# Staging of the first two FFN weight tiles: per-piece hi/lo split kept for the gate tile only, up tile split whole

A Trainium2 kernel in raw Bass, reviewed for correctness before it was run.

## The reference

~~~python
import jax, jax.numpy as jnp
from jax import lax
import numpy as np
D_MODEL = 1024
BATCH = 1
SEQ = 256
DEPTH = 2
N_MIXERS = 2
N_HEADS = 16
HEAD_DIM = D_MODEL // N_HEADS
MOBA_BLOCK = 256
MOBA_TOPK = 3
Q_CHUNK = 128
POOL_WINDOWS = (2, 4, 8, 16)
N_POOL_GROUPS = len(POOL_WINDOWS)
POOL_GROUP_DIM = D_MODEL // N_POOL_GROUPS
D_FF = ((8 * D_MODEL // 3 + 127) // 128) * 128
N_ATTN_LAYERS = (DEPTH + N_MIXERS - 1) // N_MIXERS
N_POOL_LAYERS = DEPTH // N_MIXERS
EPS = 1e-6
NEG = -1e30
kernel_name = "hybrid_moba_pool_macaron"
def rmsnorm(x, g):
    xf = x.astype(jnp.float32)
    y = xf * lax.rsqrt(jnp.mean(xf * xf, axis=-1, keepdims=True) + EPS)
    return (y * g.astype(jnp.float32)).astype(x.dtype)
def swiglu(h, w_gate, w_up, w_down):
    return (jax.nn.silu(h @ w_gate) * (h @ w_up)) @ w_down
def alibi_slopes(n_heads):
    return jnp.exp2(-8.0 * jnp.arange(1, n_heads + 1, dtype=jnp.float32) / n_heads)
def moba_attention(h, w_qkv, w_o):
    B, S, D = h.shape
    H, dh, BS = N_HEADS, HEAD_DIM, MOBA_BLOCK
    qkv = h @ w_qkv
    q, k, v = jnp.split(qkv, 3, axis=-1)
    q = q.reshape(B, S, H, dh).astype(jnp.float32) * (dh ** -0.5)
    k = k.reshape(B, S, H, dh).astype(jnp.float32)
    v = v.reshape(B, S, H, dh).astype(jnp.float32)
    nb = -(-S // BS)
    pad = nb * BS - S
    k_pad = jnp.pad(k, ((0, 0), (0, pad), (0, 0), (0, 0)))
    v_pad = jnp.pad(v, ((0, 0), (0, pad), (0, 0), (0, 0)))
    k_blk = k_pad.reshape(B, nb, BS, H, dh).transpose(0, 3, 1, 2, 4)
    v_blk = v_pad.reshape(B, nb, BS, H, dh).transpose(0, 3, 1, 2, 4)
    k_mean = jnp.mean(k_blk, axis=3)
    slopes = alibi_slopes(H)
    n_sel = min(MOBA_TOPK, nb)
    b_ix = jnp.arange(B)[:, None, None, None]
    h_ix = jnp.arange(H)[None, None, :, None]
    def chunk(ci):
        t0 = ci * Q_CHUNK
        qc = lax.dynamic_slice_in_dim(q, t0, Q_CHUNK, axis=1)
        tpos = t0 + jnp.arange(Q_CHUNK, dtype=jnp.int32)
        j = t0 // BS
        gate = jnp.einsum('bchd,bhnd->bchn', qc, k_mean)
        gate = jnp.where(jnp.arange(nb) < j, gate, NEG)
        _, sel = lax.top_k(gate, n_sel)
        valid = jnp.arange(n_sel) < j
        kg = k_blk[b_ix, h_ix, sel]
        vg = v_blk[b_ix, h_ix, sel]
        kpos_sel = sel[..., None] * BS + jnp.arange(BS, dtype=jnp.int32)
        dist_sel = (tpos[None, :, None, None, None] - kpos_sel).astype(jnp.float32)
        s_sel = jnp.einsum('bchd,bchksd->bchks', qc, kg)
        s_sel = s_sel - slopes[None, None, :, None, None] * dist_sel
        s_sel = jnp.where(valid[None, None, None, :, None], s_sel, NEG)
        k_own = lax.dynamic_slice_in_dim(k_pad, j * BS, BS, axis=1)
        v_own = lax.dynamic_slice_in_dim(v_pad, j * BS, BS, axis=1)
        kpos_own = j * BS + jnp.arange(BS, dtype=jnp.int32)
        dist_own = tpos[:, None] - kpos_own[None, :]
        s_own = jnp.einsum('bchd,bshd->bchs', qc, k_own)
        s_own = s_own - slopes[None, None, :, None] * dist_own.astype(jnp.float32)[None, :, None, :]
        s_own = jnp.where((dist_own >= 0)[None, :, None, :], s_own, NEG)
        scores = jnp.concatenate([s_sel.reshape(B, Q_CHUNK, H, n_sel * BS), s_own], axis=-1)
        p = jax.nn.softmax(scores, axis=-1)
        p_sel = p[..., :n_sel * BS].reshape(B, Q_CHUNK, H, n_sel, BS)
        o = (jnp.einsum('bchks,bchksd->bchd', p_sel, vg)
             + jnp.einsum('bchs,bshd->bchd', p[..., n_sel * BS:], v_own))
        return o
    outs = lax.map(chunk, jnp.arange(S // Q_CHUNK, dtype=jnp.int32))
    o = outs.transpose(1, 0, 2, 3, 4).reshape(B, S, D).astype(h.dtype)
    return o @ w_o
def pool_mixer(h, w_pool, scale):
    B, S, D = h.shape
    G = POOL_GROUP_DIM
    hf = h.astype(jnp.float32)
    csum = jnp.concatenate([jnp.zeros((B, 1, D), jnp.float32), lax.cumsum(hf, axis=1)], axis=1)
    t = jnp.arange(S, dtype=jnp.int32)
    groups = []
    for g, w in enumerate(POOL_WINDOWS):
        c = csum[:, :, g * G:(g + 1) * G]
        lo = jnp.maximum(t + 1 - w, 0)
        win_sum = c[:, 1:] - c[:, lo]
        cnt = jnp.minimum(t + 1, w).astype(jnp.float32)
        groups.append(win_sum / cnt[None, :, None] - hf[:, :, g * G:(g + 1) * G])
    y = jnp.stack(groups, axis=2).astype(h.dtype)
    y = jnp.einsum('bsgc,gce->bsge', y, w_pool).reshape(B, S, D)
    return y * scale
def setup_inputs(seed: int = 0) -> dict:
    key = jax.random.key(seed)
    ks = jax.random.split(key, 11)
    f32 = jnp.float32
    x = jax.random.normal(ks[0], (BATCH, SEQ, D_MODEL), f32)
    ln_gains = 1.0 + 0.02 * jax.random.normal(ks[1], (DEPTH, 3, D_MODEL), f32)
    ffn_w_gate = jax.random.normal(ks[2], (DEPTH, 2, D_MODEL, D_FF), f32) * D_MODEL ** -0.5
    ffn_w_up = jax.random.normal(ks[3], (DEPTH, 2, D_MODEL, D_FF), f32) * D_MODEL ** -0.5
    ffn_w_down = jax.random.normal(ks[4], (DEPTH, 2, D_FF, D_MODEL), f32) * D_FF ** -0.5
    attn_w_qkv = jax.random.normal(ks[5], (N_ATTN_LAYERS, D_MODEL, 3 * D_MODEL), f32) * D_MODEL ** -0.5
    attn_w_o = jax.random.normal(ks[6], (N_ATTN_LAYERS, D_MODEL, D_MODEL), f32) * D_MODEL ** -0.5
    pool_w = jax.random.normal(ks[7], (N_POOL_LAYERS, N_POOL_GROUPS, POOL_GROUP_DIM, POOL_GROUP_DIM), f32) * POOL_GROUP_DIM ** -0.5
    pool_scale = 1.0 + 0.1 * jax.random.normal(ks[8], (N_POOL_LAYERS, D_MODEL), f32)
    final_gain = 1.0 + 0.02 * jax.random.normal(ks[9], (D_MODEL,), f32)
    return {"x": x, "ln_gains": ln_gains, "ffn_w_gate": ffn_w_gate, "ffn_w_up": ffn_w_up,
            "ffn_w_down": ffn_w_down, "attn_w_qkv": attn_w_qkv, "attn_w_o": attn_w_o,
            "pool_w": pool_w, "pool_scale": pool_scale, "final_gain": final_gain}
def reference(x, ln_gains, ffn_w_gate, ffn_w_up, ffn_w_down, attn_w_qkv, attn_w_o, pool_w, pool_scale, final_gain):
    for i in range(DEPTH):
        h = rmsnorm(x, ln_gains[i, 0])
        x = x + 0.5 * swiglu(h, ffn_w_gate[i, 0], ffn_w_up[i, 0], ffn_w_down[i, 0])
        h = rmsnorm(x, ln_gains[i, 1])
        m = i // N_MIXERS
        if i % N_MIXERS == 0:
            x = x + moba_attention(h, attn_w_qkv[m], attn_w_o[m])
        else:
            x = x + pool_mixer(h, pool_w[m], pool_scale[m])
        h = rmsnorm(x, ln_gains[i, 2])
        x = x + 0.5 * swiglu(h, ffn_w_gate[i, 1], ffn_w_up[i, 1], ffn_w_down[i, 1])
    return rmsnorm(x, final_gain)
_drawn_inputs = setup_inputs
def setup_inputs(seed=0):
    import zlib
    import numpy as np
    out = dict(_drawn_inputs(seed))
    spreads = {}
    factors = {}
    for name, (base, spread) in spreads.items():
        noise = np.random.default_rng([zlib.crc32(name.encode()), seed]).standard_normal(out[name].shape)
        drawn = base * np.exp(spread * noise) if base else spread * noise
        out[name] = __import__('jax').numpy.asarray(drawn.astype(out[name].dtype))
    for name, factor in factors.items():
        out[name] = (out[name] * factor).astype(out[name].dtype)
    return out
~~~

## The kernel before

This version passed the check below.

Parts that the change does not touch are left out, as marked.

~~~python
from contextlib import ExitStack
import concourse.bass as bass
from concourse import mybir
def build_trunk(nc, x_in, ln_gains, w_gate, w_up, w_down, w_qkv, w_o, pool_w, pool_scale, final_gain, out):
    f32 = mybir.dt.float32
    f32r = mybir.dt.float32r
    ALU = mybir.AluOpType
    ACT = mybir.ActivationFunctionType
    AX = mybir.AxisListType
    P = 128
    SEQ, D = x_in.shape[1], x_in.shape[2]
    F = w_gate.shape[3]
    DC = D // P
    TT = SEQ // P
    DB = DC // 2
    GW = 256
    GM = GW // P
    GROUPS = F // GW
    HD = 64
    HEADS = D // HD
    QH = GW // HD
    QUADS = HEADS // QH
    WINDOWS = (2, 4, 8, 16)
    NPG = len(WINDOWS)
    EPS = 1e-6
    NEG = -1e30
    ROWS = DC * GW
    RAW = 3
    SPL = 6
    BODY = 6
    assert GROUPS % 2 == 1 and F % GW == 0 and SEQ == 2 * P and GM * D == ROWS and SPL == BODY and BODY % RAW == 0
    PAIRS = (GROUPS - 1) // 2
    FFN_TILES = 3 * GROUPS
    ATT_TILES = 4 * QUADS
    COUNTS = 3 + 3 * NPG
    CONSTS = COUNTS + 1 + 5 + NPG * 3 * TT
# ... lines 37 to 40 left out
    TILES = FFN3 + FFN_TILES
    ctx = ExitStack()
    with ctx:
        def sb(name, shape, dt=f32):
            return ctx.enter_context(nc.sbuf_tensor(name, shape, dt))
        def sem(name):
            return ctx.enter_context(nc.semaphore(name))
# ... lines 48 to 73 left out
        SC = 3 * P
# ... lines 75 to 85 left out
        psum = ctx.enter_context(nc.psum_tensor("psum", [P, 8, 512], f32))
        def bank(b):
            return psum[:, b, :]
        def acc_bank(b):
            return psum[:, b, :].rearrange("p (m t) -> p m t", m=2)
        def y_acc(d):
# ... lines 92 to 154 left out
        GAIN_COL = [0, DC, 2 * DC, 3 * DC, 4 * DC, 5 * DC, 7 * DC]
        POOL_SCALE_COL = 6 * DC
# ... lines 157 to 166 left out
        def _(sp):
# ... lines 168 to 171 left out
            def load(n, dst_shape, src, i=0):
                sp.wait_ge(lo_split, n + 1 + BODY * i)
                dst = raw[:, n % RAW, :]
                sp.dma_start(dst_shape(dst), src).then_inc(raw_loaded[n % RAW], 16)
            def cols(dst):
                return dst.rearrange("p (k f) -> p k f", k=DC)
            def rows(dst):
                return dst.rearrange("p (m d) -> p m d", m=GM)
            def ffn(n0, layer, side):
                g, u, dn = gate_v[layer, side], up_v[layer, side], down_v[layer, side]
                if n0 == FFN0:
                    for c in range(DB):
                        pair = slice(2 * c, 2 * c + 2)
                        sp.dma_start(cols(raw[:, 0, :])[:, pair, :], g[:, pair, 0:GW]) \
                          .then_inc(piece_loaded[c] if c < DB - 1 else raw_loaded[0], 16)
                else:
                    load(n0, cols, g[:, :, 0:GW])
                load(n0 + 1, cols, u[:, :, 0:GW])
                with loop(sp, PAIRS) as i:
                    for e in range(2):
                        j = 2 * i + (e + 1)
                        load(n0 + 2 + 3 * e, cols, g[:, :, bass.ds(j * GW, GW)], i)
                        load(n0 + 3 + 3 * e, cols, u[:, :, bass.ds(j * GW, GW)], i)
                        load(n0 + 4 + 3 * e, rows, w_down[layer, side, bass.ds((j - 1) * GW, GW), :]
                             .rearrange("(m p) d -> p m d", p=P), i)
                load(n0 + FFN_TILES - 1, rows, dn[:, GROUPS - 1])
            ffn(FFN0, 0, 0)
            for j in range(QUADS):
                for s in range(3):
                    load(ATT0 + 3 * j + s, cols, qkv_v[0][:, :, s * D + j * GW:s * D + (j + 1) * GW])
            for j in range(QUADS):
                load(ATT0 + 3 * QUADS + j, rows, wo_v[0][:, j])
# ... lines 204 to 214 left out
        def _(pool):
# ... lines 216 to 224 left out
            def late_consts():
# ... lines 226 to 232 left out
                for b, base in enumerate((0, P, 0)):
# ... lines 234 to 236 left out
                    if base == 0:
                        step(pool.affine_select(out=blk, in_=blk, compare_op=ALU.is_ge, fill=-NEG * 1e4,
                                                base=0, pattern=[[-1, P]], channel_multiplier=1))
                pool.wait_ge(x_done, DB)
                for g, w in enumerate(WINDOWS):
                    for st in range(TT):
# ... lines 243 to 247 left out
                        step(pool.tensor_tensor(b[:, st * P:(st + 1) * P], b[:, st * P:(st + 1) * P],
                                                ident[:, :], ALU.subtract))
            late_consts()
            assert built[0] == CONSTS
        def gate_tile(j):
            return 3 * j - 1 if j else 0
        def up_tile(j):
            return 3 * j if j else 1
        def down_tile(j):
            return 3 * j + 4 if j < GROUPS - 1 else FFN_TILES - 1
        def used(n, i=0):
            return SPL + n + 1 + BODY * i
        @block.tensor
        def _(pe):
            pe.sem_inc(tile_used, SPL)
            def weights(n, i=0):
                pe.wait_ge(lo_split, RAW + n + 1 + BODY * i)
            def passes(out, hi, lo, rhi, rlo, start, stop):
                nc.tensor.matmul(out, hi, rhi, start=start, stop=False, skip_group_check=True)
                nc.tensor.matmul(out, hi, rlo, start=False, stop=False, skip_group_check=True)
                return nc.tensor.matmul(out, lo, rhi, start=False, stop=stop, skip_group_check=True)
            def statistics(norm):
                pe.wait_ge(sq_sum_done, norm + 1)
                if norm not in (4, 6):
                    nc.tensor.matmul(psum[:, 4, 0:SEQ], ones[:, :], sq_sum[:, :], start=True, stop=True)
                for t in range(TT):
                    last = nc.tensor.matmul(psum[:, 4, SEQ + t:SEQ + t + 1], sq_sum[:, t * P:(t + 1) * P],
                                            ones[:, 0:1], start=True, stop=True)
                last.then_inc(stats_done, 1)
            def column_product(n, b, norm=None, stats_norm=None):
                hi, lo = col_tile(w_hi, n), col_tile(w_lo, n)
                for k in range(DC):
                    if norm is not None:
                        pe.wait_ge(xg_lo_done, norm * DC + k + 1)
                    if n < FFN0 + 2 and k % 2 == 0:
                        if k < DC - 2:
                            pe.wait_ge(piece_lo, (n - FFN0) * (DB - 1) + k // 2 + 1)
                        else:
                            pe.wait_ge(lo_split, RAW + n + 1)
                    if stats_norm is not None and k == DC // 2:
                        statistics(stats_norm)
                    for m in range(GM):
                        cols = slice(m * P, (m + 1) * P)
                        last = passes(acc_bank(b)[:, m, :], hi[:, k, cols], lo[:, k, cols],
                                      xg_hi[:, k, :], xg_lo[:, k, :], start=(k == 0 and m == 0), stop=(k == DC - 1))
                last.then_inc(tile_used, 1)
            def row_product(n, src_hi, src_lo, first=False, final=False, halfway=None):
                hi, lo = row_tile(w_hi, n), row_tile(w_lo, n)
                for d in range(DC):
                    if halfway and d == DC // 2:
                        halfway()
                    for m in range(GM):
                        cols = slice(d * P, (d + 1) * P)
                        last = passes(y_acc(d), hi[:, m, cols], lo[:, m, cols], src_hi[:, m, :], src_lo[:, m, :],
                                      start=(first and m == 0 and d % 2 == 0), stop=(final and m == GM - 1))
                    if final and d % 2 and d < DC - 1:
                        last.then_inc(y_done, 1)
                last.then_inc(tile_used, 1)
            def ffn(n0, index, norm):
                g0 = index * GROUPS
                def gate_up(j, i=0, static=False):
                    b = 2 * ((g0 + j) % 2)
                    n = n0 + gate_tile(j)
                    if n != FFN0:
                        weights(n, i)
                    if g0 + j >= 2:
                        pe.wait_ge(gate_scaled, g0 + j - 1 + 2 * i)
                    column_product(n, b, norm if static else None)
                    n = n0 + up_tile(j)
                    if n != FFN0 + 1:
                        weights(n, i)
                    if g0 + j >= 2:
                        pe.wait_ge(up_scaled, g0 + j - 1 + 2 * i)
                    column_product(n, b + 1, stats_norm=norm if static else None)
                def down(j, i=0, first=False, final=False):
                    n = n0 + down_tile(j)
                    weights(n, i)
                    pe.wait_ge(h_lo_done, g0 + j + 1 + 2 * i)
                    hb = (g0 + j) % 2
                    row_product(n, h_hi[:, hb], h_lo[:, hb], first, final)
                gate_up(0, static=True)
                gate_up(1)
                down(0, first=True)
                gate_up(2)
                down(1)
                with loop(pe, PAIRS - 1) as i:
                    gate_up(3, i)
                    down(2, i)
                    gate_up(4, i)
# ... lines 337 to 341 left out
            for d in range(DC):
                if d % (DC // 2) == 0:
                    pe.wait_ge(x_loaded[d // (DC // 2)], 16)
                for t in range(TT):
                    last = nc.tensor.transpose(y_acc(d)[:, t * P:(t + 1) * P], x_tok[:, t, d * P:(d + 1) * P],
                                               ident[:, :])
                if d % 2 and d < DC - 1:
                    last.then_inc(y_done, 1)
            last.then_inc(xT_last, 1)
            pe.wait_ge(consts_built, 3)
            pe.wait_ge(gains_done, 1)
            ffn(FFN0, 0, 0)
            def qkv_tile(j, s, norm=None, stats_norm=None):
                n = ATT0 + 3 * j + s
                weights(n)
                if j:
                    pe.wait_ge(qkv_scaled, 3 * (j - 1) + s + 1)
                elif s == 0:
                    pe.wait_ge(up_scaled, GROUPS)
                if s < 2:
                    column_product(n, s, norm, stats_norm)
                    return
                hi, lo = col_tile(w_hi, n), col_tile(w_lo, n)
                for t in range(TT):
                    toks = slice(t * P, (t + 1) * P)
                    for k in range(DC):
                        out = psum[:, 2, t * GW:(t + 1) * GW]
                        nc.tensor.matmul(out, xg_hi[:, k, toks], hi[:, k, :], start=(k == 0), stop=False,
                                         skip_group_check=True)
# ... lines 371 to 375 left out
            def out_tile(j, halfway=None):
                n = ATT0 + 3 * QUADS + j
                weights(n)
                pe.wait_ge(o_lo_done, max(j + 1, QUADS - 1))
                chunks = slice(GM * j, GM * (j + 1))
                row_product(n, o_hi[:, chunks, :], o_lo[:, chunks, :], first=(j == 0), final=(j == QUADS - 1),
                            halfway=halfway)
            def head_rows(hh):
                return slice(HD * (hh % 2), HD * (hh % 2) + HD)
            def scores(j, half):
                heads = (2 * half, 2 * half + 1)
                if half == 0:
                    pe.wait_ge(qkv_scaled, 3 * j + 2)
                for hh in heads:
                    H = QH * j + hh
                    if H >= QH:
                        pe.wait_ge(probT_copied, H - QH + 1)
                    if j == QUADS - 1 and hh == 3:
                        pe.wait_ge(probT_copied, H - 3 + 1)
                for q, keys, cols in ((slice(0, P), slice(0, P), slice(0, P)),
                                      (slice(P, SEQ), slice(0, SEQ), slice(P, SC))):
                    for hh in heads:
                        last = nc.tensor.matmul(bank(head_bank(j, hh))[:, cols], q_sb[head_rows(hh), j % 2, half, q],
# ... lines 399 to 401 left out
            def transposes(j, half):
                for hh in (2 * half, 2 * half + 1):
                    H = QH * j + hh
# ... lines 405 to 410 left out
            def values(j, half):
# ... lines 412 to 417 left out
                for t, toks, cols in ((0, slice(0, SEQ), slice(0, SEQ)), (1, slice(P, SEQ), slice(SEQ, SC))):
                    for hh in heads:
                        last = nc.tensor.matmul(acc_bank(o_bank(j))[head_rows(hh), half, toks],
                                                v_sb[:, j % 2, t, hh * HD:(hh + 1) * HD],
                                                probT[:, hh % 2, cols], start=(t == 0), stop=(t == 1),
# ... lines 423 to 427 left out
            for j in range(QUADS):
                def between(s):
                    if j < QUADS - 1:
                        qkv_tile(j + 1, s)
                    else:
                        out_tile(s)
                scores(j, 0)
# ... lines 435 to 440 left out
                if j < QUADS - 1:
                    between(2)
                    values(j, 1)
                else:
                    out_tile(2, halfway=lambda: values(j, 1))
            out_tile(QUADS - 1)
            ffn(FFN1, 1, 2)
            ffn(FFN2, 2, 3)
            weights(POOL0)
            pe.wait_ge(up_scaled, 3 * GROUPS)
            whi = w_hi[:, POOL0 % SPL, :].rearrange("p (g m e) -> p g m e", g=NPG, m=GM)
            wlo = w_lo[:, POOL0 % SPL, :].rearrange("p (g m e) -> p g m e", g=NPG, m=GM)
            for g in range(NPG):
                pe.wait_ge(xg_lo_done, 4 * DC + GM * (g + 1))
                for t in range(TT):
                    toks = slice(t * P, (t + 1) * P)
                    for m in range(GM):
                        k = GM * g + m
                        out = psum[:, g, t * GW:(t + 1) * GW]
                        nc.tensor.matmul(out, xg_hi[:, k, toks], whi[:, g, m, :], start=(m == 0), stop=False,
                                         skip_group_check=True)
# ... lines 462 to 468 left out
            for d in range(DC):
# ... lines 470 to 475 left out
                last = nc.tensor.matmul(y_acc(d)[:, P:SEQ], pool_u[:, g, 1, m * P:(m + 1) * P], band[:, g, 1, P:SEQ],
                                        start=False, stop=True, skip_group_check=True)
                if d % 2 and d < DC - 1:
                    last.then_inc(y_done, 1)
            last.then_inc(pooled, 1)
# ... lines 481 to 489 left out
        def early_tiles(j, half):
            if j == 0:
                return (ATT0 + 6, ATT0 + 7) if half else (ATT0 + 5,)
            return (ATT0 + 6 + 3 * j + half,)
        def wait_pair(eng, norm, c):
            if c < DB - 1:
                eng.wait_ge(y_done, norm * (DB - 1) + c + 1)
            elif norm == 0:
                eng.wait_ge(xT_last, 1)
            elif norm == 5:
                eng.wait_ge(pooled, 1)
            else:
                eng.wait_ge(tile_used, used({1: ATT0, 2: FFN1, 3: FFN2, 4: POOL0, 6: TILES}[norm] - 1))
        @block.scalar
        def _(act):
            def split_hi(n, i=0):
                if n >= TILES:
                    return
                act.wait_ge(raw_loaded[n % RAW], 16 * (n // RAW + 1) + 16 * (BODY // RAW) * i)
                act.wait_ge(tile_used, n + 1 + BODY * i)
                nc.scalar.activation(w_hi[:, n % SPL, :], raw[:, n % RAW, :], ACT.Copy).then_inc(hi_split, 1)
            def piece_to_hi(n, c):
                piece = slice(2 * c * GW, (2 * c + 2) * GW)
                nc.scalar.activation(w_hi[:, n, piece], raw[:, n, piece],
                                     ACT.Copy).then_inc(piece_hi if c < DB - 1 else hi_split, 1)
            def round_x(norm):
                for c in range(DB):
                    act.wait_ge(x_done, norm * DB + c + 1)
                    for d in (2 * c, 2 * c + 1):
                        nc.scalar.activation(xg_hi[:, d, :], x[:, d, :], ACT.Copy,
                                             scale=gain(norm, d)).then_inc(xg_hi_done, 1)
                    if norm == 0:
                        act.wait_ge(piece_loaded[c] if c < DB - 1 else raw_loaded[0], 16)
                        piece_to_hi(0, c)
                    else:
                        square_x(c)
            def square_x(c):
                pair = slice(2 * c, 2 * c + 2)
                nc.scalar.activation(sq[:, pair, :], x[:, pair, :], ACT.Square).then_inc(sq_done, 1)
            def boundary(norm, n0):
                if norm:
                    if norm != 5:
                        split_hi(n0 + 1)
                    round_x(norm)
                else:
                    round_x(norm)
                    act.wait_ge(raw_loaded[1], 16)
                    for c in range(DB):
                        piece_to_hi(1, c)
                    for c in range(DB):
                        square_x(c)
                split_hi(n0 + 2)
                split_hi(n0 + 3)
                root(norm)
            def root(norm, r=rstd):
                act.wait_ge(inv_mean_done, norm + 1)
                nc.scalar.activation(r[:, :], r[:, :], ACT.Sqrt).then_inc(root_done, 1)
            def ffn(n0, index):
                g0 = index * GROUPS
                def step(j, i=0):
                    n = n0 + 3 * j + 3
                    if 0 < j < GROUPS - 1:
                        split_hi(n, i)
                    act.wait_ge(gate_scaled, g0 + j + 1 + 2 * i)
                    nc.scalar.activation(s_sb, g_sb, ACT.Silu).then_inc(silu_done, 1)
                    if j < GROUPS - 1:
                        split_hi(n + 1, i)
                    act.wait_ge(h_done, g0 + j + 1 + 2 * i)
                    nc.scalar.activation(h_hi[:, (g0 + j) % 2], h_sb, ACT.Copy).then_inc(h_hi_done, 1)
                    split_hi(n + 2 if j < GROUPS - 1 else n, i)
                    if j == GROUPS - 1 and n == POOL0:
                        split_hi(FFN3)
                step(0)
                with loop(act, PAIRS - 1) as i:
                    step(1, i)
                    step(2, i)
# ... lines 566 to 568 left out
            nrows = norms.shape[0]
            act.dma_start(gains_rows[0:nrows, :], norms).then_inc(consts_loaded, 16)
            act.dma_start(gains_rows[nrows:nrows + DC, :],
                          pool_scale[0].rearrange("(c p) -> c p", p=P)).then_inc(consts_loaded, 16)
            act.dma_start(gains_rows[nrows + DC:nrows + 2 * DC, :],
                          final_gain.rearrange("(c p) -> c p", p=P)).then_inc(consts_loaded, 16)
            nc.scalar.memzero(row_sum[:, 0, 0:1]).then_inc(warm, 1)
            act.wait_ge(warm, 1)
            nc.scalar.activation(row_sum[:, 0, 1:2], row_sum[:, 0, 0:1], ACT.Square)
            act.wait_ge(gains_done, 1)
            boundary(0, FFN0)
            ffn(FFN0, 0)
            boundary(1, ATT0)
            def exps(H):
                b = H % 2
                act.wait_ge(max_done, H + 1)
                nc.scalar.activation(prob[:, b, 0:P], score[:, b, 0:P], ACT.Exp, bias=neg_max[:, b, 0:1],
                                     accum_out=row_sum[:, b, 0:1])
                nc.scalar.activation(prob[:, b, P:SC], score[:, b, P:SC], ACT.Exp, bias=neg_max[:, b, 1:2],
                                     accum_out=row_sum[:, b, 1:2]).then_inc(exp_done, 1)
            def copy_probT(j, hh):
                H = QH * j + hh
                act.wait_ge(probT_done, H + 1)
                nc.scalar.activation(probT[:, H % 2, :], bank(head_bank(j, hh))[:, 0:SC],
                                     ACT.Copy).then_inc(probT_copied, 1)
            split_hi(ATT0 + 4)
            for j in range(QUADS):
                for half in range(2):
# ... lines 597 to 599 left out
                    if j < QUADS - 1:
                        for n in early_tiles(j, half):
                            split_hi(n)
                    for hh in heads:
                        copy_probT(j, hh)
                    if j == QUADS - 1:
                        split_hi(ATT0 + 6 + 3 * j + half)
                if j < QUADS - 1:
                    split_hi(ATT0 + 8 + 3 * j)
                act.wait_ge(pv_done, QH * (j + 1))
                nc.scalar.activation(o_hi[:, GM * j:GM * (j + 1), :], acc_bank(o_bank(j)),
                                     ACT.Copy).then_inc(o_hi_done, 1)
            boundary(2, FFN1)
            ffn(FFN1, 1)
            boundary(3, FFN2)
            ffn(FFN2, 2)
            round_x(4)
            split_hi(FFN3 + 1)
            root(4, rstd_p)
            act.wait_ge(rstd_done, 5)
            act.wait_ge(tile_used, used(POOL0))
            for g in range(NPG):
                for t in range(TT):
                    last = nc.scalar.activation(pool_u[:, g, t, :], psum[:, g, t * GW:(t + 1) * GW], ACT.Copy,
                                                scale=rstd_p[:, t:t + 1])
                last.then_inc(pool_u_scaled, 1)
            boundary(5, FFN3)
            ffn(FFN3, 3)
            for d in range(DC):
                act.wait_ge(x_done, 6 * DB + d // 2 + 1)
                if d % 2 == 0:
                    square_x(d // 2)
                nc.scalar.activation(xn[:, d, :], x[:, d, :], ACT.Copy, scale=gain(6, d)).then_inc(xn_done, 1)
            root(6, rstd_p)
            act.wait_ge(out_T, 1)
            act.wait_ge(rstd_done, 7)
            for t in range(TT):
                nc.scalar.activation(x_tok[:, t, 0:512], bank(2 * t), ACT.Copy,
                                     scale=rstd_p[:, t:t + 1]).then_inc(out_scaled_act, 1)
        @block.vector
        def _(dve):
            dve.sem_inc(lo_split, RAW)
            def split_lo(n, i=0):
                if n >= TILES:
                    return
                dve.wait_ge(hi_split, n + 1 + BODY * i)
                nc.vector.tensor_tensor(w_lo[:, n % SPL, :], raw[:, n % RAW, :], w_hi[:, n % SPL, :].bitcast(f32),
                                        ALU.subtract).then_inc(lo_split, 1)
            def piece_to_lo(n, c):
                piece = slice(2 * c * GW, (2 * c + 2) * GW)
                if c < DB - 1:
                    dve.wait_ge(piece_hi, n * (DB - 1) + c + 1)
                else:
                    dve.wait_ge(hi_split, n + 1)
                nc.vector.tensor_tensor(w_lo[:, n, piece], raw[:, n, piece], w_hi[:, n, piece].bitcast(f32),
                                        ALU.subtract).then_inc(piece_lo if c < DB - 1 else lo_split, 1)
            def update_x(norm, scalar=None, split=True, per_chunk=False, squares=False):
                for c in range(DB + 1):
                    if c < DB:
                        wait_pair(dve, norm, c)
                        pair = acc_bank(4 + c)
                        xs = x[:, 2 * c:2 * c + 2, :]
                        if norm == 0:
                            ins = nc.vector.tensor_copy(xs, pair)
                        elif per_chunk:
                            for e in range(2):
                                ins = nc.vector.scalar_tensor_tensor(out=xs[:, e, :], in0=pair[:, e, :],
                                                                     scalar=scalar(2 * c + e), in1=xs[:, e, :],
                                                                     op0=ALU.mult, op1=ALU.add)
                        else:
                            ins = nc.vector.scalar_tensor_tensor(out=xs, in0=pair, scalar=scalar, in1=xs,
                                                                 op0=ALU.mult, op1=ALU.add)
                        ins.then_inc(x_done, 1)
                    if c and split:
                        for d in (2 * c - 2, 2 * c - 1):
                            dve.wait_ge(xg_hi_done, norm * DC + d + 1)
                            nc.vector.scalar_tensor_tensor(out=xg_lo[:, d, :], in0=x[:, d, :], scalar=gain(norm, d),
                                                           in1=xg_hi[:, d, :].bitcast(f32),
                                                           op0=ALU.mult, op1=ALU.subtract).then_inc(xg_lo_done, 1)
                    if c and norm == 0:
                        piece_to_lo(0, c - 1)
                    if squares and c > 1:
                        add_squares(norm, c - 1)
            def add_squares(norm, c):
                dve.wait_ge(sq_done, norm * DB + c + 1)
                if c > 1:
                    dve.wait_ge(sq_added, norm * (DB - 1) + c - 1)
                nc.vector.tensor_tensor(sq[:, 0:2, :], sq[:, 0:2, :], sq[:, 2 * c:2 * c + 2, :],
                                        ALU.add).then_inc(sq_added, 1)
            def fold_squares(norm):
                dve.wait_ge(sq_added, (norm + 1) * (DB - 1))
                nc.vector.tensor_tensor(sq_sum[:, :], sq[:, 0, :], sq[:, 1, :], ALU.add).then_inc(sq_sum_done, 1)
            def sum_squares(norm):
                for c in range(1, DB):
                    add_squares(norm, c)
                fold_squares(norm)
            def newton_step(ins):
                steps[0] += 1
                ins.then_inc(newton, 1)
                dve.wait_ge(newton, steps[0])
            steps = [0]
            def inverse_mean(norm, cols=slice(0, SEQ + TT)):
                dve.wait_ge(stats_done, norm + 1)
                newton_step(nc.vector.tensor_scalar(mean[:, cols], psum[:, 4, cols], 1.0 / D, EPS,
                                                    ALU.mult, ALU.add))
                nc.vector.reciprocal(rstd[:, cols], mean[:, cols]).then_inc(inv_mean_done, 1)
            def refine_rstd(norm, cols=slice(0, SEQ + TT)):
                r, m, rr = rstd[:, cols], mean[:, cols], rms_sq[:, cols]
                dve.wait_ge(root_done, norm + 1)
                newton_step(nc.vector.tensor_tensor(rr, r, r, ALU.mult))
                newton_step(nc.vector.scalar_tensor_tensor(out=rr, in0=rr, scalar=-0.5, in1=m,
                                                           op0=ALU.mult, op1=ALU.mult))
                nc.vector.scalar_tensor_tensor(out=r, in0=rr, scalar=1.5, in1=r,
                                               op0=ALU.add, op1=ALU.mult).then_inc(rstd_done, 1)
            def boundary(norm, n0, scalar=None, per_chunk=False):
                update_x(norm, scalar, per_chunk=per_chunk)
                if norm == 0:
                    for c in range(DB):
                        piece_to_lo(1, c)
                elif norm != 5:
                    split_lo(n0 + 1)
                sum_squares(norm)
                split_lo(n0 + 2)
                inverse_mean(norm)
                split_lo(n0 + 3)
                refine_rstd(norm)
                dve.wait_ge(rstd_done, norm + 1)
            rstd_m = rstd_t.unsqueeze(1).broadcast_to([P, GM, SEQ])
            def ffn(n0, index):
                g0 = index * GROUPS
                def step(j, i=0):
                    n = n0 + 3 * j + 3
                    gate_n, up_n = n0 + gate_tile(j), n0 + up_tile(j)
                    dve.wait_ge(tile_used, used(gate_n, i))
                    nc.vector.tensor_tensor(g_sb, acc_bank(2 * ((g0 + j) % 2)), rstd_m, ALU.mult).then_inc(gate_scaled, 1)
                    if 0 < j < GROUPS - 1:
                        split_lo(n, i)
                    dve.wait_ge(tile_used, used(up_n, i))
                    nc.vector.tensor_tensor(u_sb, acc_bank(2 * ((g0 + j) % 2) + 1), rstd_m,
                                            ALU.mult).then_inc(up_scaled, 1)
                    dve.wait_ge(silu_done, g0 + j + 1 + 2 * i)
                    dve.wait_ge(up_scaled, g0 + j + 1 + 2 * i)
                    nc.vector.tensor_tensor(h_sb, s_sb, u_sb, ALU.mult).then_inc(h_done, 1)
                    if j < GROUPS - 1:
                        split_lo(n + 1, i)
                    dve.wait_ge(h_hi_done, g0 + j + 1 + 2 * i)
                    nc.vector.tensor_tensor(h_lo[:, (g0 + j) % 2], h_sb, h_hi[:, (g0 + j) % 2].bitcast(f32),
                                            ALU.subtract).then_inc(h_lo_done, 1)
                    split_lo(n + 2 if j < GROUPS - 1 else n, i)
                    if j == GROUPS - 1 and n == POOL0:
                        split_lo(FFN3)
                step(0)
                with loop(dve, PAIRS - 1) as i:
# ... lines 753 to 758 left out
            dve.wait_ge(gains_done, 1)
            boundary(0, FFN0)
            dve.wait_ge(consts_built, COUNTS)
            nc.vector.reciprocal(count[:, :, :], count[:, :, :]).then_inc(inv_cnt_done, 1)
            ffn(FFN0, 0)
            boundary(1, ATT0, 0.5)
            def qkv_scale(j, s):
                dve.wait_ge(tile_used, used(ATT0 + 3 * j + s))
                if s == 0:
                    ins = nc.vector.scalar_tensor_tensor(out=q_sb[:, j % 2], in0=acc_bank(0), scalar=HD ** -0.5,
                                                         in1=rstd_m, op0=ALU.mult, op1=ALU.mult)
                elif s == 1:
                    ins = nc.vector.tensor_tensor(k_sb[:, j % 2], acc_bank(1), rstd_m, ALU.mult)
                else:
                    for t in range(TT):
                        ins = nc.vector.tensor_scalar(v_sb[:, j % 2, t, :], psum[:, 2, t * GW:(t + 1) * GW],
                                                      rstd_p[:, t:t + 1], None, ALU.mult)
                ins.then_inc(qkv_scaled, 1)
            def bias_and_max(j, hh):
                H = QH * j + hh
# ... lines 779 to 781 left out
                nc.vector.scalar_tensor_tensor(out=score[:, b, :], in0=dist[:, :], scalar=-slope,
                                               in1=bank(head_bank(j, hh))[:, 0:SC], op0=ALU.mult,
                                               op1=ALU.add).then_inc(score_biased, 1)
                dve.wait_ge(score_biased, H + 1)
# ... lines 786 to 788 left out
            def normalise(H):
# ... lines 790 to 792 left out
                dve.wait_ge(inv_done, H + 1)
                nc.vector.tensor_scalar(prob[:, b, 0:P], prob[:, b, 0:P], row_inv[:, b, 0:1], None, ALU.mult)
                nc.vector.tensor_scalar(prob[:, b, P:SC], prob[:, b, P:SC], row_inv[:, b, 1:2], None,
                                        ALU.mult).then_inc(prob_done, 1)
            dve.wait_ge(consts_built, CONSTS)
            qkv_scale(0, 0)
            qkv_scale(0, 1)
            split_lo(ATT0 + 4)
            for j in range(QUADS):
                for half in range(2):
# ... lines 803 to 805 left out
                    for hh in heads:
                        normalise(QH * j + hh)
                    if j == 0 and half == 0:
                        qkv_scale(0, 2)
                    for n in early_tiles(j, half):
# ... lines 811 to 816 left out
                dve.wait_ge(o_hi_done, j + 1)
                nc.vector.tensor_tensor(o_lo[:, GM * j:GM * (j + 1), :], acc_bank(o_bank(j)),
                                        o_hi[:, GM * j:GM * (j + 1), :].bitcast(f32),
                                        ALU.subtract).then_inc(o_lo_done, 1)
            boundary(2, FFN1, 1.0)
            ffn(FFN1, 1)
# ... lines 823 to 837 left out
            for t in range(TT):
                nc.vector.tensor_scalar(x_tok[:, t, 512:1024], bank(2 * t + 1), rstd_p[:, t:t + 1], None,
                                        ALU.mult).then_inc(out_scaled_dve, 1)
_INS = ["x", "ln_gains", "ffn_w_gate", "ffn_w_up", "ffn_w_down", "attn_w_qkv", "attn_w_o", "pool_w", "pool_scale",
        "final_gain"]
def kernel(**inputs):
# ... lines 844 to 848 left out
    for name in _INS:
        a = np.ascontiguousarray(inputs[name])
        arrays[f"in_{name}_dram"] = a
        args.append(nc.dram_tensor(f"in_{name}_dram", a.shape, mybir.dt.from_np(a.dtype), kind="ExternalInput").ap())
    shape = inputs["x"].shape
    out = nc.dram_tensor("out_dram", shape, mybir.dt.float32, kind="ExternalOutput").ap()
# ... lines 855 to 858 left out
~~~

## The change

The kernel splits each fp32 weight tile into a rounded high part on ScalarE and a remainder on VectorE. TensorE then runs three passes over the parts. At start-up the first two tiles were split in four pieces each, so that TensorE could begin early. This version keeps the pieces for the first gate tile, whose load also arrives in pieces. It sends the first up tile through the ordinary `split_hi`/`split_lo`/`weights` path, which removes two helpers and several special cases.

~~~diff
--- before.py
+++ after.py
@@ -278,13 +278,13 @@
                 hi, lo = col_tile(w_hi, n), col_tile(w_lo, n)
                 for k in range(DC):
                     if norm is not None:
                         pe.wait_ge(xg_lo_done, norm * DC + k + 1)
-                    if n < FFN0 + 2 and k % 2 == 0:
+                    if n == FFN0:
                         if k < DC - 2:
-                            pe.wait_ge(piece_lo, (n - FFN0) * (DB - 1) + k // 2 + 1)
+                            pe.wait_ge(piece_lo, k // 2 + 1)
                         else:
-                            pe.wait_ge(lo_split, RAW + n + 1)
+                            pe.wait_ge(lo_split, RAW + 1)
                     if stats_norm is not None and k == DC // 2:
                         statistics(stats_norm)
                     for m in range(GM):
                         cols = slice(m * P, (m + 1) * P)
@@ -313,10 +313,9 @@
                     if g0 + j >= 2:
                         pe.wait_ge(gate_scaled, g0 + j - 1 + 2 * i)
                     column_product(n, b, norm if static else None)
                     n = n0 + up_tile(j)
-                    if n != FFN0 + 1:
-                        weights(n, i)
+                    weights(n, i)
                     if g0 + j >= 2:
                         pe.wait_ge(up_scaled, g0 + j - 1 + 2 * i)
                     column_product(n, b + 1, stats_norm=norm if static else None)
                 def down(j, i=0, first=False, final=False):
@@ -507,21 +506,19 @@
                     return
                 act.wait_ge(raw_loaded[n % RAW], 16 * (n // RAW + 1) + 16 * (BODY // RAW) * i)
                 act.wait_ge(tile_used, n + 1 + BODY * i)
                 nc.scalar.activation(w_hi[:, n % SPL, :], raw[:, n % RAW, :], ACT.Copy).then_inc(hi_split, 1)
-            def piece_to_hi(n, c):
-                piece = slice(2 * c * GW, (2 * c + 2) * GW)
-                nc.scalar.activation(w_hi[:, n, piece], raw[:, n, piece],
-                                     ACT.Copy).then_inc(piece_hi if c < DB - 1 else hi_split, 1)
             def round_x(norm):
                 for c in range(DB):
                     act.wait_ge(x_done, norm * DB + c + 1)
                     for d in (2 * c, 2 * c + 1):
                         nc.scalar.activation(xg_hi[:, d, :], x[:, d, :], ACT.Copy,
                                              scale=gain(norm, d)).then_inc(xg_hi_done, 1)
                     if norm == 0:
                         act.wait_ge(piece_loaded[c] if c < DB - 1 else raw_loaded[0], 16)
-                        piece_to_hi(0, c)
+                        piece = slice(2 * c * GW, (2 * c + 2) * GW)
+                        nc.scalar.activation(w_hi[:, 0, piece], raw[:, 0, piece],
+                                             ACT.Copy).then_inc(piece_hi if c < DB - 1 else hi_split, 1)
                     else:
                         square_x(c)
             def square_x(c):
                 pair = slice(2 * c, 2 * c + 2)
@@ -532,11 +529,9 @@
                         split_hi(n0 + 1)
                     round_x(norm)
                 else:
                     round_x(norm)
-                    act.wait_ge(raw_loaded[1], 16)
-                    for c in range(DB):
-                        piece_to_hi(1, c)
+                    split_hi(n0 + 1)
                     for c in range(DB):
                         square_x(c)
                 split_hi(n0 + 2)
                 split_hi(n0 + 3)
@@ -644,16 +639,8 @@
                     return
                 dve.wait_ge(hi_split, n + 1 + BODY * i)
                 nc.vector.tensor_tensor(w_lo[:, n % SPL, :], raw[:, n % RAW, :], w_hi[:, n % SPL, :].bitcast(f32),
                                         ALU.subtract).then_inc(lo_split, 1)
-            def piece_to_lo(n, c):
-                piece = slice(2 * c * GW, (2 * c + 2) * GW)
-                if c < DB - 1:
-                    dve.wait_ge(piece_hi, n * (DB - 1) + c + 1)
-                else:
-                    dve.wait_ge(hi_split, n + 1)
-                nc.vector.tensor_tensor(w_lo[:, n, piece], raw[:, n, piece], w_hi[:, n, piece].bitcast(f32),
-                                        ALU.subtract).then_inc(piece_lo if c < DB - 1 else lo_split, 1)
             def update_x(norm, scalar=None, split=True, per_chunk=False, squares=False):
                 for c in range(DB + 1):
                     if c < DB:
                         wait_pair(dve, norm, c)
@@ -676,9 +663,15 @@
                             nc.vector.scalar_tensor_tensor(out=xg_lo[:, d, :], in0=x[:, d, :], scalar=gain(norm, d),
                                                            in1=xg_hi[:, d, :].bitcast(f32),
                                                            op0=ALU.mult, op1=ALU.subtract).then_inc(xg_lo_done, 1)
                     if c and norm == 0:
-                        piece_to_lo(0, c - 1)
+                        piece = slice((2 * c - 2) * GW, 2 * c * GW)
+                        if c < DB:
+                            dve.wait_ge(piece_hi, c)
+                        else:
+                            dve.wait_ge(hi_split, 1)
+                        nc.vector.tensor_tensor(w_lo[:, 0, piece], raw[:, 0, piece], w_hi[:, 0, piece].bitcast(f32),
+                                                ALU.subtract).then_inc(piece_lo if c < DB else lo_split, 1)
                     if squares and c > 1:
                         add_squares(norm, c - 1)
             def add_squares(norm, c):
                 dve.wait_ge(sq_done, norm * DB + c + 1)
@@ -712,12 +705,9 @@
                 nc.vector.scalar_tensor_tensor(out=r, in0=rr, scalar=1.5, in1=r,
                                                op0=ALU.add, op1=ALU.mult).then_inc(rstd_done, 1)
             def boundary(norm, n0, scalar=None, per_chunk=False):
                 update_x(norm, scalar, per_chunk=per_chunk)
-                if norm == 0:
-                    for c in range(DB):
-                        piece_to_lo(1, c)
-                elif norm != 5:
+                if norm != 5:
                     split_lo(n0 + 1)
                 sum_squares(norm)
                 split_lo(n0 + 2)
                 inverse_mean(norm)
@@ -730,9 +720,10 @@
                 def step(j, i=0):
                     n = n0 + 3 * j + 3
                     gate_n, up_n = n0 + gate_tile(j), n0 + up_tile(j)
                     dve.wait_ge(tile_used, used(gate_n, i))
-                    nc.vector.tensor_tensor(g_sb, acc_bank(2 * ((g0 + j) % 2)), rstd_m, ALU.mult).then_inc(gate_scaled, 1)
+                    nc.vector.tensor_tensor(g_sb, acc_bank(2 * ((g0 + j) % 2)), rstd_m,
+                                            ALU.mult).then_inc(gate_scaled, 1)
                     if 0 < j < GROUPS - 1:
                         split_lo(n, i)
                     dve.wait_ge(tile_used, used(up_n, i))
                     nc.vector.tensor_tensor(u_sb, acc_bank(2 * ((g0 + j) % 2) + 1), rstd_m,
~~~

## The check

The check is the build for the chip, then a run in the instruction-level simulator with its race detector on. The run must end, and the outputs must be finite and agree with the reference within bounds. The ways it can end:

A. it passes
B. a data race: two accesses to the same memory (SBUF, PSUM or DRAM) that nothing orders, a PSUM bank conflict among them
C. a semaphore race: a wait that different increments can meet, or an increment or clear that is not ordered with a wait and can change what the wait sees
D. deadlock or hang: instructions wait on each other for ever, whether the build finds the cycle, the simulator stops, or the run times out
E. NaN or inf turns up in an output or on the way
F. wrong values: finite, but they differ from the reference by more than the check allows
G. a read of memory that was never written or still holds another tile's data, or an access out of bounds
H. the build refuses the kernel: no space, an operand or instruction that the hardware rules do not allow, or a check of the builder such as low-precision accumulation
I. the chip stops the program with an error

## The review, before the run

Sizes: D=1024 gives DC=8 and DB=4. F=2816 gives GROUPS=11. RAW=3 and SPL=BODY=6. FFN0 is read as 0, as `raw[:, 0, :]` and the `n // RAW` counts require.

**Tile 0, pieces.** VectorE's inlined code runs at c=1..4 with `slice((2 * c - 2) * GW, 2 * c * GW)`, the old slice for piece c-1. It waits `piece_hi` >= 1, 2, 3 and then `hi_split` >= 1. ScalarE posts `piece_hi` three times and `hi_split` once. `piece_lo` therefore reaches 3, and `lo_split` goes from 3 to 4. TensorE at k=0..5 waits `piece_lo` >= 1,1,2,2,3,3, and at k=6,7 `lo_split` >= 4. The extra waits on odd k repeat values already met. All are reachable and each covers the columns read.

**Tile 1, whole.** `split_hi(1)` waits `raw_loaded[1]` >= 16 and `tile_used` >= 2. The second is met by `pe.sem_inc(tile_used, SPL)`, TensorE's first instruction, just as tiles 2 to 5 already relied on. `hi_split` becomes 2. `split_lo(1)` waits `hi_split` >= 2, writes all of `w_lo[:, 1]` and takes `lo_split` to 5. TensorE's `weights(1)` waits RAW+1+1 = 5. This is stronger than the old piecewise wait, so no read of slot 1 loses its ordering.

**Raw slot reuse.** `load(3)` overwrites raw slot 0 after `lo_split` >= 4, the last piece of tile 0. `load(4)` overwrites slot 1 after `lo_split` >= 5, the whole split of tile 1. `raw_loaded[1]` cannot pass 16 before ScalarE has read the slot, because `load(4)` depends on VectorE, which depends on that read. `raw_loaded[0]` gets only the last piece's 16 before `load(3)`. No wait can be met by a later DMA's partial increments.

**Deadlock.** This deserves the least trust, because TensorE now stops before the whole up product, and that product contains `statistics(0)`.
- VectorE order is `update_x`, `split_lo(1)`, `sum_squares`, `split_lo(2)`, `inverse_mean`.
- ScalarE order is `round_x`, `split_hi(1)`, four `square_x`, `split_hi(2)`, `split_hi(3)`, `root`.
- `split_lo(1)` needs only `split_hi(1)`, which needs only `load(1)`. That load waits `lo_split` >= 2, and the initial 3 meets it.
- TensorE's release at 5 comes before VectorE waits on `stats_done`. `statistics` waits `sq_sum_done`, posted after `split_lo(1)`.
- `split_hi(3)` needs `load(3)`, which needs `lo_split` >= 4, already past.

There is no cycle.

**Other boundaries.** VectorE's `if norm != 5` now also takes norm 0; norms 1, 2, 3 and 5 behave as before. ScalarE's norm 0 branch still splits tile 1 after `round_x` and before the squares. For later FFNs, `weights` on the up tile was already called. `n == FFN0` holds for the first product only.

**Counts downstream.** `hi_split`, `lo_split` and `tile_used` still rise by one per tile in tile order, so `used(n)` and the loop terms `BODY * i` keep their meaning. `piece_hi` and `piece_lo` now stop at 3, and no visible wait asks for more.

**Removed names.** No visible call to `piece_to_hi` or `piece_to_lo` remains. The omitted vector and scalar lines lie mostly in the attention, loop and later-norm code, and have no reason to call them.

**PSUM and numerics.** Banks, start flags and stop flags are unchanged. The split is the same elementwise arithmetic in one instruction instead of four. Whole-tile shapes match those of every other tile. The `g_sb` line is only rewrapped.

Chances: A 95%, B 1%, C 1%, D 1%, E 0.3%, F 0.5%, G 0.4%, H 0.7%, I 0.1%.

Forecast: A

## The result

The version passed the check.

## Which parts matter

Each of these was run through the same check:

- the change without its part at lines 282 to 286 (from `if n < FFN0 + 2 and k % 2 == 0:`) of the kernel before: deadlocked ("DeadlockException: Deadlock detected! / simulate(): machine quiescent with 51 timeline(s) still parked — deadlock: /   core 0 I-107: parked on SemWait { wait: SyncWait { sync_type: semaphore, id: 114, ant_name: Some("lo_split"), wait_mode: sem_ge_reg, wait_value: None, wait_reg: Some("SP_tmp_104") }, receive_overhead_ns: 0 }")

## Why

**Tile numbers.** FFN0 is read as 0, as in the review; with DB = 4, DC = 8 and RAW = 3 the counts follow.

**The wait that had to change with the producer.** VectorE now splits only tile 0 in pieces. The inlined code posts `piece_lo if c < DB else lo_split` at c = 1 to 4, so `piece_lo` ends at 3 and `lo_split` goes from 3 to 4. Tile 1 goes through `split_lo(n0 + 1)`, which posts `lo_split` once, to 5.

On TensorE, `if n == FFN0:` limits the piece waits to the gate tile. They ask for at most 3 at k = 4 and 5, then for `RAW + 1` = 4. All are reached.

**The run with that part left out decides this point.** With the old `if n < FFN0 + 2 and k % 2 == 0:`, the first up product (n = 1) asks at k = 0 for `piece_lo` >= (1 - 0) * 3 + 0 + 1 = 4. In code order:

- TensorE passes the gate product and `weights(n, i)` at 5, then parks at that wait. `statistics(0)` comes later in the same product, at k = 4.
- VectorE has posted all three `piece_lo`, then `split_lo(1)` and `split_lo(2)`, which bring `lo_split` to 6. It next waits for `stats_done` in `inverse_mean(0)`, which TensorE never posts.
- The load queue passes loads 2 to 5, which need `lo_split` 3 to 6. Load 6, the fifth load in the loop's first trip, needs 7 and parks.

The tool printed a timeline parked on `lo_split` with `sem_ge_reg`, which fits load 6. The part of the message shown gives neither the value nor TensorE's own wait, so the first stuck wait is found by counting.

**What orders tile 1 now.** `split_hi(1)` waits for `raw_loaded[1]` and posts `hi_split` 2. `split_lo(1)` waits for that 2. `weights(1)` waits for `lo_split` 5, so TensorE reads nothing of slot 1 before both halves are written. Had the old exception `if n != FFN0 + 1:` stayed, while the piece waits were limited to tile 0, nothing would have ordered TensorE's reads of tile 1 at k = 0 to 3, before `statistics(0)` waits for `sq_sum_done` at k = 4 (not run).

**Why the coarser wait makes no cycle.** `split_lo(1)` stands before `sum_squares(0)` and `inverse_mean(0)` on VectorE. On ScalarE, `split_hi(1)` stands after `round_x` and before the squares. Neither needs the up product. Had `split_lo(1)` and `split_lo(2)` both come after `inverse_mean(0)`, TensorE would hold at `weights(1)` before its statistics while VectorE waited for them (not run).

**The index shift.** The inlined c is one larger than the old argument. The slice `(2 * c - 2) * GW` and the tests `c < DB` were shifted together. With `c < DB - 1` kept, `piece_lo` would stop at 2 and the gate product would wait for 3 (not run).

**Raw slots.** Load 3 waits for `lo_split` 4 and load 4 for 5, so slots 0 and 1 are refilled only after VectorE's last read.

**Not settled.** No run leaves out the other parts singly. No time is shown, so the cost of waiting for the whole up tile is unknown.

## On a chip

Nothing shown ran on a chip, so the simulator pass leaves speed and on-chip accuracy open. The Trainium skill's page on TensorE says the array's clock gate falls back to half rate after an idle window of about 3.4 µs; whether the new wait before the first up product opens such a gap is not shown.

## The review in hindsight

The forecast of A was right. The deciding step was counting the piece semaphores against their waits: "`piece_hi` and `piece_lo` now stop at 3, and no visible wait asks for more", next to "`n == FFN0` holds for the first product only". The run with the old TensorE condition confirms that this pairing matters, since that condition asks for a fourth `piece_lo`.

The review named the deadlock question as the place of least trust, and that is the way the run with the part left out failed. It put the weight there on `weights(1)` standing before `statistics(0)`. It closed that by placing `split_lo(1)` ahead of the `stats_done` wait, which holds. What it did not work out is what the old condition would have done to the up tile, the count of 4 against 3. That was not needed for the forecast.

## What to carry to other kernels

When a producer stops signalling in pieces and signals once per tile, find every wait on the piece semaphore and recount its highest threshold against the remaining increments. One stale condition on the consumer asked here for a fourth increment where only three are posted, and the run ended in a deadlock. The tool's message named a parked timeline on another semaphore, `lo_split`, so a parked wait in such a report may lie downstream of the one that is short.
